# A change to a kernel

A Trainium2 kernel in Tile. Each change is traced through the code before it is run; then its result is given, and at the end why.

## The inputs

From the reference program:

~~~python
D_MODEL = 2048
BATCH = 1
SEQ = 256
DEPTH = 1
HEAD_DIM = 128
NSA_HEADS = 8
NSA_KV_HEADS = 2
SB_HEADS = 8
ROT_DIM = HEAD_DIM // 4
ROPE_THETA = 500000.0
CMP_LEN = 32
CMP_STRIDE = 16
SEL_LEN = 64
SEL_TOPN = 16
WINDOW = 512
FORCE_BONUS = 1000.0
QBLOCK = 128
SEL_QBLOCK = 32
MEM_LEN = 256
X_HEADS = 4
N_GROUPS = 4
EXPERTS_PER_GROUP = 8
N_EXPERTS = N_GROUPS * EXPERTS_PER_GROUP
D_EXPERT = 512
TOPK_IN_GROUP = 2
EPS = 1e-6
NSA_Q_W = NSA_HEADS * HEAD_DIM
NSA_KV_W = NSA_KV_HEADS * HEAD_DIM
SB_W = SB_HEADS * HEAD_DIM
X_W = X_HEADS * HEAD_DIM
IN_SIZES = (NSA_Q_W,) + (NSA_KV_W,) * 6 + (3 * NSA_HEADS, SB_W, SB_W, SB_W, D_MODEL, D_MODEL)
IN_WIDTH = sum(IN_SIZES)
kernel_name = "hybrid_nsa_stickbreak_hmoe_block"
~~~

The reference program's inputs, by name, type and shape:

~~~text
x: float32 [1, 256, 2048]
mem: float32 [1, 256, 2048]
positions: int32 [1, 256]
g_mix: float32 [1, 2048]
w_in: float32 [1, 2048, 9752]
cmp_pe_k: float32 [1, 32, 128]
cmp_w1_k: float32 [1, 4096, 128]
cmp_w2_k: float32 [1, 128, 128]
cmp_pe_v: float32 [1, 32, 128]
cmp_w1_v: float32 [1, 4096, 128]
cmp_w2_v: float32 [1, 128, 128]
w_br_nsa: float32 [1, 1024, 2048]
w_br_sb: float32 [1, 1024, 2048]
w_o: float32 [1, 2048, 2048]
g_cross: float32 [1, 2048]
g_mem: float32 [1, 2048]
w_cq: float32 [1, 2048, 512]
w_ck: float32 [1, 2048, 512]
w_cv: float32 [1, 2048, 512]
w_co: float32 [1, 512, 2048]
g_moe: float32 [1, 2048]
w_rg: float32 [1, 2048, 4]
b_rg: float32 [1, 4]
w_re: float32 [1, 2048, 32]
b_re: float32 [1, 32]
w_eg: float32 [1, 4, 8, 2048, 512]
w_eu: float32 [1, 4, 8, 2048, 512]
w_ed: float32 [1, 4, 8, 512, 2048]
g_final: float32 [2048]
~~~

## The kernel

This version passes the check below. Parts that the changes do not touch are left out, as marked.

~~~python
import math
from collections import deque
from contextlib import ExitStack
import numpy as np
import concourse.bass as bass
import concourse.tile as tile
from concourse import mybir
from concourse._compat import with_exitstack
F32 = mybir.dt.float32
F32R = mybir.dt.float32r
BF = mybir.dt.bfloat16
I32 = mybir.dt.int32
AF = mybir.ActivationFunctionType
OP = mybir.AluOpType
AX = mybir.AxisListType
P = 128
D = 2048
T = 256
NEG = -1e30
EPS = 1e-6
SCALE = 128.0 ** -0.5
NE = 32
SL = 64
TWO_PI_PARTS = 6
MANUAL = False
def _pi_parts():
    r, parts = 2.0 * math.pi, []
    for _ in range(TWO_PI_PARTS - 1):
        e = math.floor(math.log2(r)) - 5
        c = math.floor(r / 2.0 ** e) * 2.0 ** e
        parts.append(c)
        r -= c
    parts.append(r)
    return parts
_CST = {}
def _constants():
    p = np.arange(P)[:, None]
# ... lines 38 to 48 left out
    for i in range(2):
        t = p + i * P
        parts.append((f"cmpb{i}", np.where((blk < 15) & (16 * blk + 31 <= t), 0.0, NEG)))
    parts.append(("vis", np.concatenate([(p >= 31).astype(np.float32), np.ones((P, 1))], 1)))
    parts.append(("iota", np.broadcast_to(np.concatenate([np.arange(SL), np.arange(SL)]), (P, 2 * SL))))
    inv = np.float32(500000.0) ** (-np.arange(16, dtype=np.float32) * np.float32(2.0 / 32))
    parts.append(("inv", np.broadcast_to(inv, (P, 16))))
    s = np.zeros((P, 32))
    s[np.arange(P), np.arange(P) % 32] = 1.0
    parts.append(("fold", s))
    parts.append(("desc", np.broadcast_to(64.0 - np.arange(8), (P, 8))))
    off = 0
    for n, a in parts:
# ... lines 62 to 64 left out
_CST_ARRAY = _constants()
class Pump:
    def __init__(self, banks):
        self.queue, self.active, self.done = deque(), [], set()
        self.banks, self.width = banks, 2
    def add(self, gen, name=None):
        self.queue.append((gen, name))
    def now(self, gen, name=None):
        self.active.insert(0, (gen, name, True))
    def step(self):
        while self.queue and sum(not x[2] for x in self.active) < self.width:
            self.active.append((*self.queue.popleft(), False))
        for it in list(self.active):
            try:
                next(it[0])
            except StopIteration:
                self.active.remove(it)
                self.done.add(it[1])
    def until(self, *names):
        for _ in range(4000):
            if all(n in self.done for n in names):
                return
            self.step()
        raise RuntimeError(f"never done: {names}")
    def wait(self, *names):
        while not all(n in self.done for n in names):
            yield
    def take(self, n=1):
        while self.banks < n:
            yield
        self.banks -= n
    def give(self, n=1):
        self.banks += n
@with_exitstack
def tile_block(ctx: ExitStack, tc: tile.TileContext, A, out, stop=None, dbg=None):
    nc = tc.nc
    mm = nc.tensor.matmul
    V, S = nc.vector, nc.scalar
    manual = ctx.enter_context(ExitStack())
    if MANUAL:
        manual.enter_context(tc.manual_schedule())
    cst = ctx.enter_context(tc.tile_pool(name="cst", bufs=1))
    big = ctx.enter_context(tc.tile_pool(name="big", bufs=22))
    wpool = ctx.enter_context(tc.tile_pool(name="wpool", bufs=6))
    ps = ctx.enter_context(tc.tile_pool(name="ps", bufs=4, space=bass.MemoryType.PSUM))
    sm = ctx.enter_context(tc.tile_pool(name="sm", bufs=4))
    rt = ctx.enter_context(tc.tile_pool(name="rt", bufs=1))
    att_stack, whl_stack = ExitStack(), ExitStack()
    att = att_stack.enter_context(tc.tile_pool(name="att", bufs=2))
    whl = whl_stack.enter_context(tc.tile_pool(name="whl", bufs=2, side="right"))
    pump = Pump(4)
    def a4(shape, dt, name):
        return big.tile(shape, dt, name=name, tag="a4")
    def wload(ap, pool=None):
        t = (pool or wpool).tile(list(ap.shape), F32, name="w", tag="w")
        nc.sync.dma_start(t, ap)
        return t
    def tap(name, ap):
        if dbg is not None and "d_" + name in dbg:
            nc.sync.dma_start(dbg["d_" + name], ap)
    def psum(tag, name="pt"):
        return ps.tile([P, 512], F32, name=name, tag=tag)
    def tok(i):
        return slice(i * P, (i + 1) * P)
    def split(hi, lo, src, scale=None):
        if scale is None:
            S.copy(hi, src)
            V.tensor_tensor(lo, src, hi.bitcast(F32), op=OP.subtract)
        else:
            S.activation(hi, src, AF.Copy, scale=scale)
            V.scalar_tensor_tensor(lo, src, scale, hi.bitcast(F32), op0=OP.mult, op1=OP.subtract)
    gains = cst.tile([P, 4, 16], F32, name="gains")
    nc.gpsimd.dma_start(gains, A["gains"])
    ct = cst.tile([P, _CST_ARRAY.shape[1]], F32, name="ct")
    nc.gpsimd.dma_start(ct, A["cst"])
    pos_i = cst.tile([P, 2], I32, name="pos_i")
    nc.gpsimd.dma_start(pos_i, A["pos"])
    gw = a4([P, 16, 24], F32, "gw")
    nc.gpsimd.dma_start(gw, A["w_g"])
    peT = cst.tile([P, 2, 32], F32, name="peT")
    nc.gpsimd.dma_start(peT, A["peT"])
    w2 = cst.tile([P, 2, P], F32, name="w2")
    nc.gpsimd.dma_start(w2, A["w2"])
    wr = cst.tile([P, 16, 36], F32, name="wr")
    nc.gpsimd.dma_start(wr, A["w_r"])
    br = cst.tile([P, 36], F32, name="br")
    nc.gpsimd.dma_start(br, A["b_r"].to_broadcast([P, 36]))
    def C(n):
        o, w = _CST[n]
        return ct[:, o:o + w]
    ident = C("ident")
    every = range(4)
    order = [A["w_in"][s, q] for s in (0, 1, 4, 2, 3, 5, 6, 7, 8, 9, 10, 11, 12, 13, 14) for q in every]
    order += [A["w_bra"][s, q] for s in every for q in range(2)]
    for s in every:
        order += [A["w_in"][15 + s, q] for q in every] + [A["w_brb"][s, q] for q in range(2)]
    order += [A["w_o"][s, q] for s in every for q in every]
    for n in ("w_cq", "w_ck", "w_cv"):
        order += [A[n][q] for q in every]
    order += [A["w_co"][s] for s in every]
    st = {"used": 0, "split": 0}
    halves, raw = {}, {}
    def split_next():
        n = st["split"]
        if n >= 2 * len(order):
            return
        st["split"] += 1
        c, hh = divmod(n, 2)
        if hh == 0:
            raw[c] = wload(order[c])
        wh = whl.tile([P, 2, 512], F32R, name="wh")
        wl = whl.tile([P, 2, 512], F32R, name="wl")
        split(wh, wl, raw[c][:, 2 * hh:2 * hh + 2])
        halves[n] = (wh, wl)
    def next_half():
        n = st["used"]
        st["used"] += 1
        while st["split"] <= n + 1 and st["split"] < 2 * len(order):
            split_next()
        return halves.pop(n)
    count = [0]
    def slab(nq, L, finish, name, pre=None, steps=1):
        if count[0] >= 2:
            pump.until(f"slab{count[0] - 2}")
        acc = [psum("acc", "acc") for _ in range(2)]
        for q in range(nq):
            if pre:
                pre(q)
            for hh in range(2):
                wh, wl = next_half()
                hi, lo = L[q]
                for jj in range(2):
                    j = 2 * hh + jj
                    first, last = q + j == 0, 4 * q + j == 4 * nq - 1
                    for i in range(2):
                        mm(acc[i], hi[:, j, tok(i)], wh[:, jj], start=first, stop=False)
                        mm(acc[i], hi[:, j, tok(i)], wl[:, jj], start=False, stop=False)
                        mm(acc[i], lo[:, j, tok(i)], wh[:, jj], start=False, stop=last)
                    for _ in range(steps):
                        pump.step()
        me = f"slab{count[0]}"
        count[0] += 1
        def run():
            yield from finish(acc)
            pump.done.add(me)
        pump.now(run(), name)
    def rstd_of(ss, name, keep):
        v = sm.tile([P, 2], F32, name="rv")
        V.tensor_scalar(v, ss, 1.0 / D, EPS, op0=OP.mult, op1=OP.add)
        r = keep.tile([P, 2], F32, name=name)
        S.activation(r, v, AF.Ln)
        S.activation(r, r, AF.Exp, scale=-0.5)
        t = sm.tile([P, 2], F32, name="rt")
        V.tensor_tensor(t, r, r, op=OP.mult)
        V.tensor_tensor(t, t, v, op=OP.mult)
        V.tensor_scalar(t, t, -0.5, 1.5, op0=OP.mult, op1=OP.add)
        V.tensor_tensor(r, r, t, op=OP.mult)
        return r
    def rows(key):
        return [wload(A[key][h]) for h in range(2)]
    def row_stats(tiles, name, res):
        ss = sm.tile([P, 2, 2], F32, name="ss")
        for h in range(2):
            for i in range(2):
                junk = att.tile([P, 1024], BF, name="junk", bufs=1)
                S.activation(junk, tiles[h][:, i], AF.Square, accum_out=ss[:, i, h:h + 1])
                yield
        s2 = sm.tile([P, 2], F32, name="s2")
        V.tensor_reduce(out=s2, in_=ss, axis=AX.X, op=OP.add)
        yield
        res[name] = rstd_of(s2, name, cst)
    R = {}
    identb = cst.tile([P, P], BF, name="identb")
    causb = cst.tile([P, P], BF, name="causb")
    strb = cst.tile([P, P], BF, name="strb")
    cmpb = cst.tile([P, 2, 16], BF, name="cmpb")
    cosx = cst.tile([P, 2, 32], F32, name="cosx")
    sinx = cst.tile([P, 2, 32], F32, name="sinx")
    def tables():
        V.tensor_copy(identb, ident)
        V.tensor_copy(causb, C("causal"))
        V.tensor_copy(strb, C("strict"))
        for i in range(2):
            V.tensor_copy(cmpb[:, i], C(f"cmpb{i}"))
        yield
        pos_f = sm.tile([P, 2], F32, name="pos_f")
        V.tensor_copy(pos_f, pos_i)
        ang = sm.tile([P, 2, 16], F32, name="ang")
        for i in range(2):
            V.tensor_scalar(ang[:, i], C("inv"), pos_f[:, i:i + 1], None, op0=OP.mult)
        yield
        nrot = sm.tile([P, 2, 16], F32, name="nrot")
        V.tensor_scalar(nrot, ang, 1.0 / (2.0 * math.pi), None, op0=OP.mult)
        V.tensor_scalar(nrot, nrot, 12582912.0, 12582912.0, op0=OP.add, op1=OP.subtract)
        for c in _pi_parts():
            V.scalar_tensor_tensor(ang, nrot, -float(c), ang, op0=OP.mult, op1=OP.add)
            yield
        V.tensor_scalar(ang, ang, 3.1415925, -3.1415925, op0=OP.min, op1=OP.max)
        S.activation(sinx[:, :, 16:32], ang, AF.Sin)
        V.tensor_scalar(sinx[:, :, 0:16], sinx[:, :, 16:32], -1.0, None, op0=OP.mult)
        S.activation(ang, ang, AF.Abs)
        V.tensor_scalar(ang, ang, -1.0, math.pi / 2, op0=OP.mult, op1=OP.add)
        S.activation(cosx[:, :, 0:16], ang, AF.Sin)
        V.tensor_copy(cosx[:, :, 16:32], cosx[:, :, 0:16])
    def scales():
        yield from row_stats(R["x_rows"], "rx", R)
        R["rxs"] = cst.tile([P, 2], F32, name="rxs")
        V.tensor_scalar(R["rxs"], R["rx"], SCALE, None, op0=OP.mult)
        R["nrx"] = cst.tile([P, 2], F32, name="nrx")
        V.tensor_scalar(R["nrx"], R["rx"], -1.0, None, op0=OP.mult)
    def natural(acc, scale, n=512):
        nat = att.tile([P, 512], F32, name="nat")
        S.activation(nat[:, :n], acc, AF.Copy, scale=scale)
        return nat
    def rope(nat, i, nh):
        x = nat[:, :nh * P].rearrange("p (h d) -> p h d", h=nh)
        t1 = att.tile([P, 4, 32], F32, name="rope1")
        t2 = att.tile([P, 4, 32], F32, name="rope2")
        cb = cosx[:, i, None, :].to_broadcast([P, nh, 32])
        V.tensor_tensor(t1[:, :nh], x[:, :, 0:32], cb, op=OP.mult)
        for a, b in ((0, 16), (16, 0)):
            sb = sinx[:, i, None, a:a + 16].to_broadcast([P, nh, 16])
            V.tensor_tensor(t2[:, :nh, a:a + 16], x[:, :, b:b + 16], sb, op=OP.mult)
        V.tensor_tensor(x[:, :, 0:32], t1[:, :nh], t2[:, :nh], op=OP.add)
    def to_T(nat, n, dst, i):
        yield from pump.take()
        tp = psum("att", "tp")
        for x in range(n):
            nc.tensor.transpose(tp[:, tok(x)], nat[:, tok(x)], ident)
        yield
        V.tensor_copy(dst[:, :, tok(i)], tp[:, :n * P].rearrange("p (h t) -> p h t", h=n))
        pump.give()
    kvcT = a4([P, 4, T], F32, "kvcT")
    def fin_kvc(acc):
        yield from pump.wait("scales", "tables")
        for i in range(2):
            nat = natural(acc[i], R["rx"][:, i:i + 1])
            yield
            rope(nat, i, 2)
            yield
            yield from to_T(nat, 4, kvcT, i)
    kcT = cst.tile([P, 2, 16], F32, name="kcT")
    vc = cst.tile([16, 2, P], F32, name="vc")
    def compress():
        hid = []
        for b in range(2):
            xb = a4([P, 32, 32], F32, "xb")
            nc.gpsimd.memset(xb, 0.0)
            yield from pump.wait("kvc")
            for kv in range(2):
                src = kvcT[:, 2 * b + kv].rearrange("p (c l) -> p l c", l=16)
                for a in range(2):
                    V.tensor_tensor(xb[:, 16 * a:16 * a + 16, kv * 16:kv * 16 + 15], src[:, :, a:a + 15],
                                    peT[:, b, 16 * a:16 * a + 16, None].to_broadcast([P, 16, 15]), op=OP.add)
                yield
            yield from pump.take()
            hp = psum("att", "hp")
            for h in range(2):
                w = att.tile([P, 16, P], F32, name="PT1", tag="PT1", bufs=1)
                nc.gpsimd.dma_start(w, A["w1"][b, h])
                for ll in range(16):
                    l = 16 * h + ll
                    j = l % 4
                    mm(hp[32 * j:32 * j + 32, :P], xb[:, l], w[:, ll], start=l < 4, stop=l >= 28)
                yield
            hs = att.tile([P, P], F32, name="hs")
            V.tensor_copy(hs, hp[:, :P])
            yield
            ht = hp[:, P:]
            mm(ht[:, :32], hs, C("fold"), start=True, stop=True)
            yield
            e = sm.tile([P, 32], F32, name="he")
            S.activation(e, ht[:, :32], AF.Exp, scale=-1.0)
            V.tensor_scalar(e, e, 1.0, None, op0=OP.add)
            V.reciprocal(e, e)
            hd = sm.tile([P, 32], F32, name="hd")
            V.tensor_tensor(hd, ht[:, :32], e, op=OP.mult)
            pump.give()
            hid.append(hd)
            yield
        yield from pump.take()
        kp = psum("att", "kp")
        mm(kp[:, :32], w2[:, 0], hid[0], start=True, stop=True)
        V.tensor_copy(kcT.rearrange("p a b -> p (a b)"), kp[:, :32])
        for kv in range(2):
            mm(kp[:16, 128 + kv * P:128 + (kv + 1) * P], hid[1][:, kv * 16:kv * 16 + 16], w2[:, 1], start=True, stop=True)
        V.tensor_copy(vc.rearrange("p a b -> p (a b)"), kp[:16, 128:128 + 2 * P])
        pump.give()
    kswT = a4([P, 4, T], F32, "kswT")
    vsw = a4([P, 2, 512], F32, "vsw")
    def fin_kv(c):
        def fin(acc):
            yield from pump.wait("scales", "tables")
            for i in range(2):
                nat = natural(acc[i][:, :256], R["rx"][:, i:i + 1], 256)
                S.activation(vsw[:, i, c * 256:c * 256 + 256], acc[i][:, 256:], AF.Copy, scale=R["rx"][:, i:i + 1])
                yield
                rope(nat, i, 2)
                yield
                yield from to_T(nat, 2, kswT[:, 2 * c:2 * c + 2], i)
        return fin
    def fin_T(dst, scale, roped):
        def fin(acc):
            for i in range(2):
                nat = natural(acc[i], R[scale][:, i:i + 1])
                yield
                if roped:
                    rope(nat, i, 4)
                    yield
                yield from to_T(nat, 4, dst, i)
        return fin
    def fin_nat(dst, scale):
        def fin(acc):
            for i in range(2):
                S.activation(dst[:, i], acc[i], AF.Copy, scale=R[scale][:, i:i + 1])
                yield
        return fin
    gn = cst.tile([P, 2, 24], F32, name="gn")
    def head_gates():
        gs = a4([P, 16, 64], F32R, "gs")
        nc.gpsimd.memset(gs.bitcast(F32), 0.0)
        split(gs[:, :, 0:24], gs[:, :, 32:56], gw)
        yield
        yield from pump.take()
        gp = psum("att", "gp")
        for k in range(16):
            for x in range(2):
                mm(gp[:64, :T], gs[:, k], XL[k // 4][x][:, k % 4], start=k + x == 0, stop=k + x == 16)
        yield
        gc = att.tile([64, T], F32, name="gc", bufs=1)
        S.copy(gc, gp[:64, :T])
        yield
        for i in range(2):
            mm(gp[:, 256 + 32 * i:288 + 32 * i], gc[:, tok(i)], C("fold")[:64], start=True, stop=True)
        yield
        for i in range(2):
# ... lines 401 to 404 left out
    OA = [(a4([P, 4, T], F32R, "oh"), a4([P, 4, T], F32R, "ol")) for _ in range(2)]
    QN = [None, None]
    unit = {}
    def cmp_part(kv, i):
        h0 = kv * 4
        yield from pump.wait("compress", "head_gates", f"q{kv}")
        yield from pump.take()
        cp = psum("att", "cp")
        cv = cp[:, :64].rearrange("p (h c) -> p h c", h=4)
        for hh in range(4):
            mm(cv[:, hh], QN[kv][:, hh, tok(i)], kcT[:, kv], start=True, stop=False)
            mm(cv[:, hh], identb, cmpb[:, i], start=False, stop=True)
        yield
        m = sm.tile([P, 4], F32, name="cm")
        V.tensor_reduce(out=m, in_=cv, axis=AX.X, op=OP.max, negate=True)
        pc = sm.tile([P, 4, 16], F32, name="pc")
        V.tensor_tensor(pc, cv, m[:, :, None].to_broadcast([P, 4, 16]), op=OP.add)
        pump.give()
        S.activation(pc, pc, AF.Exp)
        yield
        den = sm.tile([P, 4], F32, name="cden")
# ... lines 426 to 428 left out
        V.scalar_tensor_tensor(den, den, C("vis")[:, i:i + 1], gsel, op0=OP.mult, op1=OP.mult)
        V.tensor_tensor(pc, pc, den[:, :, None].to_broadcast([P, 4, 16]), op=OP.mult)
        yield
        yield from pump.take()
        pct = psum("att", "pct")
        for hh in range(4):
            nc.tensor.transpose(pct[:16, tok(hh)], pc[:, hh], ident)
        yield
        pcT = att.tile([16, 512], F32, name="pcT")
# ... lines 438 to 440 left out
    def sel_head(kv, i, hh):
        n, nb, h = (i + 1) * P, 2 * (i + 1), kv * 4 + hh
        qT = QN[kv]
        yield from pump.wait(f"q{kv}", "kv0", "kv1", "head_gates")
        if hh == 0:
            yield from pump.wait(("pv", kv - 1, i) if kv else "compress")
            unit[kv, i, "PT"] = att.tile([P, nb, 4, P], F32, name=f"PT{i}", tag=f"PT{i}", bufs=1)
        PT = unit[kv, i, "PT"]
        yield from pump.take()
        sp = psum("att", "sp")
        sv = sp[:, :2 * n].rearrange("p (b s) -> p b s", b=2)
        mm(sv, qT[:, hh, tok(i)], kswT[:, kv:4:2, :n], start=True, stop=False)
        mm(sv[:, :, i * P:], identb, causb[:, None, :].to_broadcast([P, 2, P]), start=False, stop=True)
        yield
        m = sm.tile([P, 2], F32, name="m")
        V.tensor_reduce(out=m, in_=sv, axis=AX.X, op=OP.max, negate=True)
        pn = att.tile([P, 2, T], F32, name="pn", bufs=3)
        den = sm.tile([P, 2], F32, name="den")
# ... lines 459 to 469 left out
        for x in range(nb):
            b, j = divmod(x, i + 1)
            nc.tensor.transpose(tp[:, tok(x)], pn[:, b, tok(j)], ident)
        yield
        S.copy(PT[:, :, hh], tp[:, :nb * P].rearrange("p (x t) -> p x t", x=nb))
        pump.give()
    def pv_part(kv, i):
        nb = 2 * (i + 1)
        yield from pump.wait(("cmp", kv, i), *((kv, i, hh) for hh in range(4)))
        yield from pump.take()
        PT = unit[kv, i, "PT"]
        o = psum("att", "o")
        mm(o, vc[:, kv], unit[kv, i, "pcT"], start=True, stop=False)
        for x in range(nb):
            b, j = divmod(x, i + 1)
            mm(o, vsw[:, j, b * 256 + kv * P:b * 256 + kv * P + P], PT[:, x], start=False, stop=x == nb - 1)
        yield
        oh, ol = OA[kv]
        split(oh[:, :, tok(i)], ol[:, :, tok(i)], o.rearrange("p (h t) -> p h t", h=4))
        pump.give()
    def add_nsa(kv):
        for i in range(2):
            pump.add(cmp_part(kv, i), ("cmp", kv, i))
            for hh in range(4):
                pump.add(sel_head(kv, i, hh), (kv, i, hh))
            pump.add(pv_part(kv, i), ("pv", kv, i))
    OB = [None, None]
    KQV = [None, None]
    def sb_pair(g, pr):
        yield from pump.wait(f"sk{g}", f"sq{g}", f"sv{g}")
        kT, qT, v = KQV[g]
        yield from pump.take(2)
        if pr == 0:
            OB[g] = (a4([P, 4, T], F32R, "oh"), a4([P, 4, T], F32R, "ol"))
        Z, E, AT = [], [], []
        for x in range(2):
            hh = 2 * pr + x
            z = psum("att", "z")
            mm(z[:, 0:T], kT[:, hh, 0:P], qT[:, hh], start=True, stop=True, skip_group_check=True)
            mm(z[:, 0:P], identb, strb, start=False, stop=True, skip_group_check=True)
            mm(z[:, T:T + P], kT[:, hh, P:T], qT[:, hh, P:T], start=False, stop=True, skip_group_check=True)
            mm(z[:, T:T + P], identb, strb, start=False, stop=True, skip_group_check=True)
            Z.append(z)
        yield
        for x in range(2):
            E.append(att.tile([P, 384], F32, name="sbe"))
            S.activation(E[x], Z[x][:, :384], AF.Abs)
        yield
        for x in range(2):
            S.activation(E[x], E[x], AF.Exp, scale=-1.0)
        yield
        for x in range(2):
            S.activation(E[x], E[x], AF.Ln, bias=1.0)
        yield
        for x in range(2):
            V.scalar_tensor_tensor(E[x], Z[x][:, :384], 0.0, E[x], op0=OP.max, op1=OP.add)
        yield
        for x in range(2):
            mm(Z[x][:, :384], C("lneg"), E[x], start=False, stop=True, skip_group_check=True)
            mm(Z[x][:, P:T], C("nones"), E[x][:, T:], start=False, stop=True, skip_group_check=True)
        yield
        for x in range(2):
            AT.append(att.tile([P, 384], F32, name="sba"))
            S.activation(AT[x], Z[x][:, :384], AF.Exp)
        pump.give(2)
        yield
        yield from pump.take()
        o = psum("att", "o")
        ov = o.rearrange("p (h t) -> p h t", h=2)
        for x in range(2):
            hh = 2 * pr + x
            mm(ov[:, x], v[:, 0, tok(hh)], AT[x][:, :T], start=True, stop=False, skip_group_check=True)
            mm(ov[:, x, P:], v[:, 1, tok(hh)], AT[x][:, T:], start=False, stop=True, skip_group_check=True)
        yield
        oh, ol = OB[g]
        split(oh[:, 2 * pr:2 * pr + 2], ol[:, 2 * pr:2 * pr + 2], ov)
        pump.give()
    XL, raw_x = [], []
    def load_xT(key):
        for q in range(4):
            t = wpool.tile([P, 4, T], F32, name="w", tag="w")
            raw_x.append((t, A[key][q]))
    def split_xT(q, gi, L):
        t, src = raw_x[q]
        hi, lo = a4([P, 4, T], F32R, "xhi"), a4([P, 4, T], F32R, "xlo")
        for j in range(4):
            k = 4 * q + j
            split(hi[:, j], lo[:, j], t[:, j], gains[:, gi, k:k + 1])
        L.append((hi, lo))
    def pre_x(q):
        if q == 0:
            for r in range(2):
                t = wpool.tile([P, 4, T], F32, name="w", tag="w")
                nc.sync.dma_start(t, A["xT"][r])
                raw_x.append((t, None))
            split_xT(0, 0, XL)
        if q < 3:
            if q < 2:
                t = wpool.tile([P, 4, T], F32, name="w", tag="w")
                nc.sync.dma_start(t, A["xT"][q + 2])
                raw_x.append((t, None))
        if q > 0:
            split_xT(q, 0, XL)
        if q == 2:
            R["x_rows"] = rows("x_nat")
            pump.add(tables(), "tables")
            pump.add(scales(), "scales")
    slab(4, XL, fin_kvc, "kvc", pre=pre_x)
    pump.add(compress(), "compress")
    slab(4, XL, fin_kv(0), "kv0")
    pump.add(head_gates(), "head_gates")
    slab(4, XL, fin_kv(1), "kv1")
    for kv in range(2):
        QN[kv] = a4([P, 4, T], F32, "qT")
        slab(4, XL, fin_T(QN[kv], "rxs", True), f"q{kv}")
        add_nsa(kv)
    for g in range(2):
        KQV[g] = (a4([P, 4, T], F32, "kT"), a4([P, 4, T], F32, "qT"), a4([P, 2, 512], F32, "v"))
        slab(4, XL, fin_T(KQV[g][0], "rx", False), f"sk{g}")
        slab(4, XL, fin_T(KQV[g][1], "rxs", False), f"sq{g}")
        slab(4, XL, fin_nat(KQV[g][2], "rx"), f"sv{g}")
        for pr in range(2):
            pump.add(sb_pair(g, pr), ("sb", g, pr))
    def fin_gate(dst):
        def fin(acc):
            for i in range(2):
                S.activation(dst[:, i], acc[i], AF.Sigmoid, scale=R["rx"][:, i:i + 1])
            yield
        return fin
    GA = []
    for s in every:
        GA.append(a4([P, 2, 512], F32, "ga"))
        slab(4, XL, fin_gate(GA[s]), f"ga{s}")
    pump.until(("pv", 0, 0), ("pv", 0, 1), ("pv", 1, 0), ("pv", 1, 1))
    def fin_ya(s):
        def fin(acc):
            for i in range(2):
                V.tensor_tensor(GA[s][:, i], GA[s][:, i], acc[i], op=OP.mult)
            yield
        return fin
    for s in every:
        slab(2, OA, fin_ya(s), f"ya{s}")
    pump.until(*(("sb", g, pr) for g in range(2) for pr in range(2)))
    ML = []
    def fin_yb(s, gb):
        def fin(acc):
            mh, ml = a4([P, 4, T], F32R, "mh"), a4([P, 4, T], F32R, "ml")
            ML.append((mh, ml))
            for i in range(2):
                V.tensor_tensor(gb[:, i], gb[:, i], acc[i], op=OP.mult)
# ... lines 620 to 625 left out
                yield
                split(mh[:, :, tok(i)], ml[:, :, tok(i)], tp.rearrange("p (h t) -> p h t", h=4))
                pump.give()
                yield
        return fin
    for s in every:
        gb = a4([P, 2, 512], F32, "gb")
        slab(4, XL, fin_gate(gb), f"gb{s}")
        slab(2, OB, fin_yb(s, gb), f"yb{s}")
    X1, CL = [], []
    ss1 = cst.tile([P, 2, 4], F32, name="ss1")
    def squares(xr, ss, s):
        for i in range(2):
            junk = att.tile([P, 1024], BF, name="junk", bufs=1)
            S.activation(junk[:, :512], xr[:, i], AF.Square, accum_out=ss[:, i, s:s + 1])
    def turn(xr, pr):
        tp = psum("att", "tp").rearrange("p (a t) -> p a t", a=2)
        for a in range(2):
            for i in range(2):
                nc.tensor.transpose(tp[:, a, tok(i)], xr[:, i, tok(2 * pr + a)], ident)
        return tp
    def fin_o(s, xr):
        def fin(acc):
# ... lines 649 to 651 left out
            ch, cl = a4([P, 4, T], F32R, "ch"), a4([P, 4, T], F32R, "cl")
            for pr in range(2):
                yield from pump.take()
                tp = turn(xr, pr)
                yield
                for a in range(2):
                    j = 2 * pr + a
                    split(ch[:, j], cl[:, j], tp[:, a], gains[:, 1, 4 * s + j:4 * s + j + 1])
                pump.give()
            CL.append((ch, cl))
            squares(xr, ss1, s)
        return fin
    pre_o = lambda q: pump.until(f"yb{q}")
    for s in every:
        xr = a4([P, 2, 512], F32, "x1")
        nc.gpsimd.dma_start(xr, A["x_slab"][s])
        X1.append(xr)
        slab(4, ML, fin_o(s, xr), f"o{s}", pre=pre_o if s == 0 else None)
    MX, kmT, vm = [], a4([P, 4, T], F32, "kmT"), a4([P, 2, 512], F32, "vm")
    qcT = a4([P, 4, T], F32, "qcT")
    def mem_T():
        raw_x.clear()
        for q in range(4):
            t = wpool.tile([P, 4, T], F32, name="w", tag="w")
            nc.sync.dma_start(t, A["memT"][q])
            raw_x.append((t, None))
        R["m_rows"] = rows("mem_nat")
        for q in range(4):
            hi, lo = a4([P, 4, T], F32R, "xhi"), a4([P, 4, T], F32R, "xlo")
            MX.append((hi, lo))
            for j in range(4):
                k = 4 * q + j
                split(hi[:, j], lo[:, j], raw_x[q][0][:, j], gains[:, 2, k:k + 1])
                yield
            pump.done.add(f"mx{q}")
        yield from row_stats(R["m_rows"], "rm", R)
    def x_scale():
        s2 = sm.tile([P, 2], F32, name="s2")
        V.tensor_reduce(out=s2, in_=ss1, axis=AX.X, op=OP.add)
        yield
        r1 = rstd_of(s2, "r1", cst)
        R["r1s"] = cst.tile([P, 2], F32, name="r1s")
        V.tensor_scalar(R["r1s"], r1, SCALE, None, op0=OP.mult)
    def fin_cq(acc):
        yield from x_scale()
        yield from fin_T(qcT, "r1s", False)(acc)
    def fin_ck(acc):
        yield from pump.wait("mem")
        yield from fin_T(kmT, "rm", False)(acc)
    pump.add(mem_T(), "mem")
    slab(4, CL, fin_cq, "cq", pre=lambda q: pump.until(f"o{q}"))
    slab(4, MX, fin_ck, "ck", pre=lambda q: pump.until(f"mx{q}"))
    OC = (a4([P, 4, T], F32R, "oh"), a4([P, 4, T], F32R, "ol"))
    def cross(hh):
        yield from pump.wait("cq", "ck")
        yield from pump.take()
        sp = psum("att", "sp").rearrange("p (i s) -> p i s", i=2)
        for i in range(2):
            mm(sp[:, i], qcT[:, hh, tok(i)], kmT[:, hh], start=True, stop=True)
        yield
        m = sm.tile([P, 2], F32, name="m")
        V.tensor_reduce(out=m, in_=sp, axis=AX.X, op=OP.max, negate=True)
        pn = att.tile([P, 2, T], F32, name="pn", bufs=3)
        den = sm.tile([P, 2], F32, name="den")
        for i in range(2):
            S.activation(pn[:, i], sp[:, i], AF.Exp, bias=m[:, i:i + 1], accum_out=den[:, i:i + 1])
        pump.give()
        yield
        V.reciprocal(den, den)
        for i in range(2):
            V.tensor_scalar(pn[:, i], pn[:, i], den[:, i:i + 1], None, op0=OP.mult)
        yield
        yield from pump.take()
        tp = psum("att", "tp").rearrange("p (j t) -> p j t", j=2)
        for j in range(2):
            for i in range(2):
                nc.tensor.transpose(tp[:, j, tok(i)], pn[:, i, tok(j)], ident)
        yield
        if hh == 0:
            unit["x"] = att.tile([P, 4, 2, T], F32, name="PT1", tag="PT1", bufs=1)
        pT = unit["x"][:, hh]
        V.tensor_copy(pT, tp)
        pump.give()
        yield from pump.wait("cv")
        yield from pump.take()
        o = psum("att", "o")
        for j in range(2):
            mm(o[:, :T], vm[:, j, tok(hh)], pT[:, j], start=j == 0, stop=j == 1)
        yield
        split(OC[0][:, hh], OC[1][:, hh], o[:, :T])
        pump.give()
    pump.width = 4
    for hh in range(4):
        pump.add(cross(hh), ("x", hh))
    slab(4, MX, fin_nat(vm, "rm"), "cv")
    pump.until(*(("x", hh) for hh in range(4)))
    ss2 = cst.tile([P, 2, 4], F32, name="ss2")
    pump.banks -= 1
    lp = psum("att", "lp")
    X2 = X1
    def fin_co(s):
        xr = X2[s]
        def fin(acc):
            for i in range(2):
                V.tensor_tensor(xr[:, i], xr[:, i], acc[i], op=OP.add)
            yield
            nt = a4([P, 4, T], F32, "nt")
            for pr in range(2):
                yield from pump.take()
                tp = turn(xr, pr)
                yield
                V.tensor_tensor(nt[:, 2 * pr:2 * pr + 2], tp,
                                gains[:, 3, 4 * s + 2 * pr:4 * s + 2 * pr + 2, None].to_broadcast([P, 2, T]), op=OP.mult)
                pump.give()
            squares(xr, ss2, s)
            yield
            for j in range(4):
                k = 4 * s + j
                for i in range(2):
                    mm(lp[:, i * 36:i * 36 + 36], nt[:, j, tok(i)], wr[:, k], start=k + i == 0, stop=k == 15,
                       skip_group_check=True)
        return fin
    for s in every:
        slab(1, [OC], fin_co(s), f"co{s}")
    pump.until(*(f"co{s}" for s in every))
    s2 = sm.tile([P, 2], F32, name="s2")
    V.tensor_reduce(out=s2, in_=ss2, axis=AX.X, op=OP.add)
    r2 = rstd_of(s2, "r2", cst)
    def r_(shape, name):
        return rt.tile(shape, F32, name=name)
    def bc(ap, axis, shape):
        return ap.unsqueeze(axis).to_broadcast(shape)
    lg = r_([P, 2, 36], "lg")
    V.tensor_tensor(lg, lp[:, :72].rearrange("p (i e) -> p i e", i=2), bc(r2, 2, [P, 2, 36]), op=OP.mult)
    V.tensor_tensor(lg, lg, bc(br, 1, [P, 2, 36]), op=OP.add)
    def first_max(src, n, name):
        m = r_([P, 2], name + "m")
        V.tensor_reduce(out=m, in_=src, axis=AX.X, op=OP.max)
        q = r_([P, 2, n], name + "q")
        V.tensor_tensor(q, src, bc(m, 2, [P, 2, n]), op=OP.is_equal)
        dsc = bc(C("desc")[:, :n], 1, [P, 2, n])
        V.tensor_tensor(q, q, dsc, op=OP.mult)
        f = r_([P, 2], name + "f")
        V.tensor_reduce(out=f, in_=q, axis=AX.X, op=OP.max)
        V.tensor_tensor(q, dsc, bc(f, 2, [P, 2, n]), op=OP.is_equal)
        return m, q
# ... lines 798 to 831 left out
    rk = psum("acc", "rk")
    mm(rk[:, 0:32], C("before"), sel[:, 0], start=True, stop=True)
    mm(rk[:, 32:64], C("ones"), sel[:, 0], start=True, stop=False)
    mm(rk[:, 32:64], C("before"), sel[:, 1], start=False, stop=True)
    for i in range(2):
        mm(rk[:, 64:96], C("ones"), sel[:, i], start=i == 0, stop=i == 1)
    most = r_([P, 1], "most")
    V.tensor_reduce(out=most, in_=rk[:, 64:96], axis=AX.X, op=OP.max)
    most_i = rt.tile([P, 1], I32, name="most_i")
    V.tensor_copy(most_i, most)
    slot = r_([P, 2, 32], "slot")
    V.scalar_tensor_tensor(slot, rk[:, :64].rearrange("p (i e) -> p i e", i=2), 1.0, sel, op0=OP.add, op1=OP.mult)
    V.tensor_scalar(slot, slot, -1.0, None, op0=OP.add)
    if stop == "front":
        for s in every:
            nc.sync.dma_start(dbg["x2"][:, :, s], X2[s])
        nc.sync.dma_start(dbg["lg"], lg)
        nc.sync.dma_start(dbg["comb"], comb)
        nc.sync.dma_start(dbg["slot"], slot)
        att_stack.close()
        whl_stack.close()
# ... lines 853 to 855 left out
    mo = ctx.enter_context(tc.tile_pool(name="mo", bufs=2))
    wleft = ctx.enter_context(tc.tile_pool(name="wleft", bufs=3))
    wright = ctx.enter_context(tc.tile_pool(name="wright", bufs=2, side="right"))
    YS = [a4([P, 2, 512], F32, "y") for _ in every]
    slots = [wpool] * 6 + [wleft] * 3 + [wright] * 2
    loaded = [0]
    def wnext(ap):
        p = slots[loaded[0] % len(slots)]
        loaded[0] += 1
        return wload(ap, p)
    XT = {}
    def gather_unit(g, u):
        if u == 0:
# ... lines 869 to 873 left out
            XT[g] = ([], pg_)
        q, pr = divmod(u, 2)
        L, pg_ = XT[g]
        if pr == 0:
            L.append(a4([P, 4, T], F32, "xt"))
        gp = psum("att", "gx").rearrange("p (a t) -> p a t", a=2)
        for a in range(2):
            j = 2 * pr + a
            for i in range(2):
                mm(gp[:, a], X2[q][:, i, tok(j)], pg_[:, i].rearrange("p e s -> p (e s)"), start=i == 0, stop=i == 1)
        V.tensor_tensor(L[q][:, 2 * pr:2 * pr + 2], gp,
                        gains[:, 3, 4 * q + 2 * pr:4 * q + 2 * pr + 2, None].to_broadcast([P, 2, T]), op=OP.mult)
    def scatter(first, pT, ds, s):
        for i in range(2):
            yp = psum("att", "yp")
            mm(yp, pT[:, i], ds, start=True, stop=True)
            V.tensor_tensor(YS[s][:, i], (X2 if first else YS)[s][:, i], yp, op=OP.add)
    for u in range(8):
        gather_unit(0, u)
    bg, pend = deque(), deque()
    for p in range(NE // 2):
# ... lines 895 to 897 left out
        pcm = mo.tile([P, 2, 2, SL], F32, name="pcm")
# ... lines 899 to 903 left out
        H = []
        pT = mo.tile([P, 2, P], F32, name="pT")
        for x in range(2):
            e = 2 * p + x
            es = slice((e % 4) * SL, (e % 4) * SL + SL)
            L = XT[g][0]
# ... lines 910 to 936 left out
            h = mo.tile([P, 4, SL], F32, name="h", bufs=3)
            S.activation(h, tp[:, :, :SL], AF.Silu)
            V.tensor_tensor(h, h, tp[:, :, SL:], op=OP.mult)
            H.append(h)
        for s in every:
            wd = [wnext(A["w_ed"][2 * p + x, s]) for x in range(2)]
# ... lines 943 to 949 left out
            S.copy(ds, dd)
            pend.append((p == 0, pT, ds, s))
            if s:
                scatter(*pend.popleft())
# ... lines 954 to 956 left out
    with tc.If(full > SL):
        over = mo.tile([P, 2, 32], F32, name="over")
        V.tensor_scalar(over, slot, float(SL), None, op0=OP.is_ge)
        V.tensor_tensor(over, over, comb, op=OP.mult)
        dg = mo.tile([P, 2, P], F32, name="pT")
        for i in range(2):
            V.tensor_scalar(dg[:, i], ident, r2[:, i:i + 1], None, op0=OP.mult)
        XA = []
        for q in range(4):
            xt = a4([P, 4, T], F32, "xt")
            for j in range(4):
                gp = psum("att", "gx")
# ... lines 969 to 972 left out
        with tc.For_i(0, NE, 1) as e:
            co = mo.tile([P, 2], F32, name="co")
# ... lines 975 to 977 left out
            for q in range(4):
                for b, key in enumerate(("w_eg", "w_eu")):
                    w = wpool.tile([P, 4, 512], F32, name="w", tag="w")
# ... lines 981 to 984 left out
            HT = []
# ... lines 986 to 995 left out
            for s in every:
                w = wpool.tile([P, 4, 512], F32, name="w", tag="w")
# ... lines 998 to 1006 left out
    ss3 = rt.tile([P, 2, 4], F32, name="ss3")
# ... lines 1008 to 1011 left out
    s2 = sm.tile([P, 2], F32, name="s2")
# ... lines 1013 to 1018 left out
_IN_ORDER = [1024, 1536, 0, 512, 2048, 3608, 2584, 4632, 4120, 3096, 5144] + [5656 + 512 * s for s in range(8)]
def layout(inputs):
    f = {k: np.asarray(v) for k, v in inputs.items()}
    cc = np.ascontiguousarray
    def slabs(w, cols):
        k = w.shape[0] // 512
        return np.stack([cc(w[:, c:c + 512].reshape(k, 4, P, 512).transpose(0, 2, 1, 3)) for c in cols])
    def halves(x):
        return cc(x.reshape(2, P, 2, 1024).transpose(2, 1, 0, 3))
    def tr(x):
        return cc(x.T.reshape(4, 4, P, T).transpose(0, 2, 1, 3))
    x, mem, w_in = f["x"][0], f["mem"][0], f["w_in"][0]
    every = range(0, D, 512)
    A = {
# ... lines 1033 to 1055 left out
def kernel(**inputs):
    import concourse.bacc as _bacc
    from concourse.bass_utils import run_bass_kernel_spmd as _run
    arrays = layout(inputs)
    nc = _bacc.Bacc("TRN2", target_bir_lowering=False, num_devices=1)
    A = {n: nc.dram_tensor("in_" + n, a.shape, mybir.dt.from_np(a.dtype), kind="ExternalInput").ap()
         for n, a in arrays.items()}
    out = nc.dram_tensor("out", (2, P, D), F32, kind="ExternalOutput").ap()
    with tile.TileContext(nc) as tc:
        tile_block(tc, A, out)
    r = _run(nc, [{"in_" + n: a for n, a in arrays.items()}], core_ids=[0])
    return r.results[0]["out"].reshape(1, T, D)
~~~

## The check

Each version is built for the chip and then run in the instruction-level simulator with its race detector on. The run must end, and the outputs must be finite and agree with the reference within bounds. A version can fail by a data race, a semaphore race, a deadlock, NaN or inf, wrong values, a read of memory that it has not written, or a refusal by the build. The simulator fills memory that was never written with NaN and refuses most reads of bytes that still belong to an earlier tile. Tile gives a tile its slot at its first write; tiles of one tag take their slots in the order in which the code first writes them, while other ready work may be reordered; a deadlock over slots is found when the kernel is built. The race detector takes semaphore waits and drains, with what follows from them, as order. Queue order serves between TensorE's matmuls and transposes, except in the row-tile case below; on another engine it does not order a compute instruction's write after an earlier compute instruction's read, whatever the distance. It also counts as data races, when nothing orders them, two engines on one PSUM bank and 32-partition quadrant, reads included; two matmuls from different row tiles of one tiling mode into one bank and quadrant; and two Pool instructions in which different Q7 cores both read or both write the same 16 partitions, the cores being counted from each operand's start partition. A wait on an engine's compute instruction covers its earlier compute instructions. Most reads of SBUF or PSUM bytes last written under another tensor's name are refused, padding included.

## Change 1, to the kernel above

~~~diff
--- before.py
+++ after.py
@@ -22,7 +22,7 @@
 NE = 32
 SL = 64
 TWO_PI_PARTS = 6
-MANUAL = False
+MANUAL = True
 def _pi_parts():
     r, parts = 2.0 * math.pi, []
     for _ in range(TWO_PI_PARTS - 1):
@@ -134,21 +134,21 @@
             S.activation(hi, src, AF.Copy, scale=scale)
             V.scalar_tensor_tensor(lo, src, scale, hi.bitcast(F32), op0=OP.mult, op1=OP.subtract)
     gains = cst.tile([P, 4, 16], F32, name="gains")
-    nc.gpsimd.dma_start(gains, A["gains"])
     ct = cst.tile([P, _CST_ARRAY.shape[1]], F32, name="ct")
-    nc.gpsimd.dma_start(ct, A["cst"])
     pos_i = cst.tile([P, 2], I32, name="pos_i")
-    nc.gpsimd.dma_start(pos_i, A["pos"])
-    gw = a4([P, 16, 24], F32, "gw")
-    nc.gpsimd.dma_start(gw, A["w_g"])
+    gw = att.tile([P, 16, 24], F32, name="gw", tag="sba")
     peT = cst.tile([P, 2, 32], F32, name="peT")
-    nc.gpsimd.dma_start(peT, A["peT"])
     w2 = cst.tile([P, 2, P], F32, name="w2")
-    nc.gpsimd.dma_start(w2, A["w2"])
     wr = cst.tile([P, 16, 36], F32, name="wr")
-    nc.gpsimd.dma_start(wr, A["w_r"])
     br = cst.tile([P, 36], F32, name="br")
-    nc.gpsimd.dma_start(br, A["b_r"].to_broadcast([P, 36]))
+    def load_small():
+        nc.sync.dma_start(ct, A["cst"])
+        nc.sync.dma_start(pos_i, A["pos"])
+        nc.sync.dma_start(peT, A["peT"])
+        nc.sync.dma_start(w2, A["w2"])
+        nc.sync.dma_start(gw, A["w_g"])
+        nc.sync.dma_start(wr, A["w_r"])
+        nc.sync.dma_start(br, A["b_r"].to_broadcast([P, 36]))
     def C(n):
         o, w = _CST[n]
         return ct[:, o:o + w]
@@ -170,7 +170,7 @@
             return
         st["split"] += 1
         c, hh = divmod(n, 2)
-        if hh == 0:
+        if c not in raw:
             raw[c] = wload(order[c])
         wh = whl.tile([P, 2, 512], F32R, name="wh")
         wl = whl.tile([P, 2, 512], F32R, name="wl")
@@ -220,11 +220,11 @@
         V.tensor_scalar(t, t, -0.5, 1.5, op0=OP.mult, op1=OP.add)
         V.tensor_tensor(r, r, t, op=OP.mult)
         return r
-    def rows(key):
-        return [wload(A[key][h]) for h in range(2)]
-    def row_stats(tiles, name, res):
+    def row_stats(tiles, name, res, key):
         ss = sm.tile([P, 2, 2], F32, name="ss")
         for h in range(2):
+            tiles.append(wload(A[key][h]))
+            yield
             for i in range(2):
                 junk = att.tile([P, 1024], BF, name="junk", bufs=1)
                 S.activation(junk, tiles[h][:, i], AF.Square, accum_out=ss[:, i, h:h + 1])
@@ -267,7 +267,7 @@
         S.activation(cosx[:, :, 0:16], ang, AF.Sin)
         V.tensor_copy(cosx[:, :, 16:32], cosx[:, :, 0:16])
     def scales():
-        yield from row_stats(R["x_rows"], "rx", R)
+        yield from row_stats(R["x_rows"], "rx", R, "x_nat")
         R["rxs"] = cst.tile([P, 2], F32, name="rxs")
         V.tensor_scalar(R["rxs"], R["rx"], SCALE, None, op0=OP.mult)
         R["nrx"] = cst.tile([P, 2], F32, name="nrx")
@@ -321,7 +321,7 @@
             hp = psum("att", "hp")
             for h in range(2):
                 w = att.tile([P, 16, P], F32, name="PT1", tag="PT1", bufs=1)
-                nc.gpsimd.dma_start(w, A["w1"][b, h])
+                nc.sync.dma_start(w, A["w1"][b, h])
                 for ll in range(16):
                     l = 16 * h + ll
                     j = l % 4
@@ -497,6 +497,8 @@
     KQV = [None, None]
     def sb_pair(g, pr):
         yield from pump.wait(f"sk{g}", f"sq{g}", f"sv{g}")
+        if g or pr:
+            yield from pump.wait(("sb", g, 0) if pr else ("sb", 0, 1))
         kT, qT, v = KQV[g]
         yield from pump.take(2)
         if pr == 0:
@@ -529,7 +531,7 @@
             mm(Z[x][:, P:T], C("nones"), E[x][:, T:], start=False, stop=True, skip_group_check=True)
         yield
         for x in range(2):
-            AT.append(att.tile([P, 384], F32, name="sba"))
+            AT.append(att.tile([P, 384], F32, name="sba", tag="sba"))
             S.activation(AT[x], Z[x][:, :384], AF.Exp)
         pump.give(2)
         yield
@@ -544,36 +546,45 @@
         oh, ol = OB[g]
         split(oh[:, 2 * pr:2 * pr + 2], ol[:, 2 * pr:2 * pr + 2], ov)
         pump.give()
-    XL, raw_x = [], []
-    def load_xT(key):
-        for q in range(4):
-            t = wpool.tile([P, 4, T], F32, name="w", tag="w")
-            raw_x.append((t, A[key][q]))
-    def split_xT(q, gi, L):
-        t, src = raw_x[q]
-        hi, lo = a4([P, 4, T], F32R, "xhi"), a4([P, 4, T], F32R, "xlo")
+    XL = []
+    def xT_tile(key, q):
+        t = wpool.tile([P, 4, T], F32, name="w", tag="w")
+        nc.sync.dma_start(t, A[key][q])
+        return t
+    def xT_split(t, q, gi, L):
+        L.append((a4([P, 4, T], F32R, "xhi"), a4([P, 4, T], F32R, "xlo")))
         for j in range(4):
             k = 4 * q + j
-            split(hi[:, j], lo[:, j], t[:, j], gains[:, gi, k:k + 1])
-        L.append((hi, lo))
+            split(L[q][0][:, j], L[q][1][:, j], t[:, j], gains[:, gi, k:k + 1])
+            yield
+    nc.sync.dma_start(gains, A["gains"])
+    xt = [xT_tile("xT", 0)]
+    raw[0] = wpool.tile([P, 4, 512], F32, name="w", tag="w")
+    for hh in range(2):
+        nc.sync.dma_start(raw[0][:, 2 * hh:2 * hh + 2], order[0][:, 2 * hh:2 * hh + 2])
+    for q in range(1, 4):
+        xt.append(xT_tile("xT", q))
+        raw[q] = wload(order[q])
+    w0 = [(whl.tile([P, 2, 512], F32R, name="wh"), whl.tile([P, 2, 512], F32R, name="wl")) for _ in range(2)]
+    for j, _ in enumerate(xT_split(xt[0], 0, 0, XL)):
+        n, jj = divmod(j, 2)
+        split(w0[n][0][:, jj], w0[n][1][:, jj], raw[0][:, j])
+    halves[0], halves[1] = w0
+    st["split"] = 2
+    def x_rest():
+        for q in range(1, 4):
+            yield from xT_split(xt[q], q, 0, XL)
     def pre_x(q):
         if q == 0:
-            for r in range(2):
-                t = wpool.tile([P, 4, T], F32, name="w", tag="w")
-                nc.sync.dma_start(t, A["xT"][r])
-                raw_x.append((t, None))
-            split_xT(0, 0, XL)
-        if q < 3:
-            if q < 2:
-                t = wpool.tile([P, 4, T], F32, name="w", tag="w")
-                nc.sync.dma_start(t, A["xT"][q + 2])
-                raw_x.append((t, None))
-        if q > 0:
-            split_xT(q, 0, XL)
+            pump.now(x_rest(), "x_rest")
+        if q == 1:
+            load_small()
+            R["x_rows"] = []
+            pump.now(tables(), "tables")
         if q == 2:
-            R["x_rows"] = rows("x_nat")
-            pump.add(tables(), "tables")
-            pump.add(scales(), "scales")
+            pump.now(scales(), "scales")
+        while len(XL) <= q:
+            pump.step()
     slab(4, XL, fin_kvc, "kvc", pre=pre_x)
     pump.add(compress(), "compress")
     slab(4, XL, fin_kv(0), "kv0")
@@ -670,21 +681,15 @@
     MX, kmT, vm = [], a4([P, 4, T], F32, "kmT"), a4([P, 2, 512], F32, "vm")
     qcT = a4([P, 4, T], F32, "qcT")
     def mem_T():
-        raw_x.clear()
+        nxt = xT_tile("memT", 0)
         for q in range(4):
-            t = wpool.tile([P, 4, T], F32, name="w", tag="w")
-            nc.sync.dma_start(t, A["memT"][q])
-            raw_x.append((t, None))
-        R["m_rows"] = rows("mem_nat")
-        for q in range(4):
-            hi, lo = a4([P, 4, T], F32R, "xhi"), a4([P, 4, T], F32R, "xlo")
-            MX.append((hi, lo))
-            for j in range(4):
-                k = 4 * q + j
-                split(hi[:, j], lo[:, j], raw_x[q][0][:, j], gains[:, 2, k:k + 1])
-                yield
+            cur = nxt
+            if q < 3:
+                nxt = xT_tile("memT", q + 1)
+            yield from xT_split(cur, q, 2, MX)
             pump.done.add(f"mx{q}")
-        yield from row_stats(R["m_rows"], "rm", R)
+        R["m_rows"] = []
+        yield from row_stats(R["m_rows"], "rm", R, "mem_nat")
     def x_scale():
         s2 = sm.tile([P, 2], F32, name="s2")
         V.tensor_reduce(out=s2, in_=ss1, axis=AX.X, op=OP.add)
~~~

### Trace

1. The diff, hunk by hunk.
 - `MANUAL` becomes True, so `tc.manual_schedule()` is entered.
 - The small DMAs other than that of `gains` move into `load_small` on `nc.sync`; `gw` moves from tag a4 to att tag `sba`.
 - `split_next` loads when `c not in raw`.
 - `row_stats` loads its own two `w` tiles.
 - `scales` passes a key; the `w1` DMA moves to sync.
 - `sb_pair` waits for the previous pair; its `AT` tag `sba` is now explicit.
 - The first x and weight tiles are issued before slab 0; `x_rest` and a new `pre_x` appear.
 - `mem_T` loads one tile ahead.

2. `gw` in `sba`. 16*24 = 384 fp32 equals the [P, 384] `AT` tile. Can `AT` take its slot before `head_gates` reads it? `sb_pair` is queued behind all NSA units, whose `cmp_part` and `sel_head` wait for "head_gates", with width 2. The read is emitted first. Closed.

3. Who writes the constants before they are read? `gains` is loaded before `xT_split(xt[0], ...)`. In `pre_x(1)`, `load_small()` precedes `pump.now(tables(), "tables")`, and `compress`, `head_gates` and the router come later. `ident = C("ident")` is only a view. Closed.

4. `XL` by hand. `XL[0]` is complete before slab 0, because the `enumerate` drains all four j. `x_rest` advances once per step and q=0 has four steps, so `XL[1]` has j 0..3 at q=1. After 8 steps `XL[2]` is complete, after 12 `XL[3]`. The `while len(XL) <= q` loop never needs to step. Every `hi[:, j]` is written before its matmul. Closed.

5. `halves`: `st["split"] = 2` with halves 0 and 1 filled. At n=1, `split_next` makes half 2 in `whl` (bufs 2), after half 0's matmuls were emitted. `raw[0]` to `raw[3]` exist, so `order[4]` is the next load. Closed.

6. Tag `w`, 6 slots: xt0, raw0, xt1, raw1, xt2, raw2 fill them; xt3 and raw3 come next, before any split in the code. Do they hang? On separate queues, sync waits on xt3 while ScalarE and VectorE split xt0 and raw0, whose DMAs and `gains` were issued earlier. These splits need nothing behind xt3, so per-engine order has no cycle. A schedule that held one total order over all engines would stick here; the printed lines do not settle that.

7. `sbe` and `sba` in `sb_pair`: two pairs interleaved would have put four `sbe` tiles in two slots; the new wait serialises them. Slot pressure on a4: from the start of slab kv0 (16 steps each), `sk1`'s kT is written near step 129 and `ga0` near 177, while serial pairs of about 9 steps end near 181. When `ga0` is written only XL 8, OA 4, KQV[1] 3, OB 4 and GA need slots, under 22. Closed.

8. `MANUAL` has one more effect: each engine's instructions stay in emission order, which is what the name and the change's added pair waits point to. With that order kept, a slot wait at a queue's head blocks everything behind it. Where does a first write wait for an accessor emitted later? `cross` is the candidate: `pump.width = 4`, four crosses, but `pn = att.tile([P, 2, T], F32, name="pn", bufs=3)`.

9. Timing of `cross`. Is "mem" done by then? `mem_T` needs about 24 steps, and cq plus ck give at least 32, so yes. `fin_ck` starts with slab cv: step 1 natural, step 2 transposes, step 3 copy and the next natural, step 4 transposes, step 5 copy, and "ck" is done. It sits at the front of `active`, so all four crosses pass their wait in step 5. `fin_ck` has given its bank back, so 4 banks serve four `take()` calls, and all four emit `sp`. In step 6 all four emit the max and `S.activation(pn[:, i], sp[:, i], AF.Exp, ...)`. Step 7 emits `V.reciprocal` and `V.tensor_scalar(pn...)`; step 8 emits the transposes.

10. Slots at step 6: pn0, pn1 and pn2 take the three. pn3's Exp, on ScalarE, must wait for one to be released. The earliest release needs that pn's `tensor_scalar` (VectorE, step 7) and transposes (TensorE, step 8), all emitted later. Does VectorE reach that `tensor_scalar`?

11. Slab cv runs two steps per half: half 2 has steps 5 and 6, half 3 has 7 and 8. Between steps 6 and 7, `next_half()` for half 3 calls `split_next()` for half 4 (`order` has more chunks, so it does not return early). That emits `S.copy(hi, src)` on ScalarE, behind pn3's Exp, and `V.tensor_tensor(lo, src, hi.bitcast(F32), ...)` on VectorE, which reads that `hi`. Step 7's reciprocals and `tensor_scalar` stand behind this `lo` on VectorE.

12. The cycle: Exp of pn3 waits for the release of pn0; that needs `tensor_scalar` of pn0; it stands behind `lo` of half 4; `lo` waits for `S.copy` of `hi`; that stands behind the Exp of pn3. With pn1 or pn2 in place of pn0 the chain is the same, as their `tensor_scalar` is also in step 7. Free scheduling could issue the `tensor_scalar` ahead of `lo`; kept order cannot.

13. The rest: `mem_T` now holds two `w` tiles, with `L[q]` appended before use, and `mx{q}` is marked after its four splits. `row_stats` appends before reading. `w1` on sync waits for matmuls emitted earlier. No earlier fault in these; left-out lines are not judged.

14. Weighing: data paths and initial writes close. The kept emission order meets a three-slot `pn` pool with four lockstep crosses, and VectorE and ScalarE then wait on each other. A total order would stick even sooner, at xt3. Both lead to a slot deadlock, expected at the build. The remaining doubt is how strictly the manual mode keeps order.

Verdict before the run: it deadlocks (chance of passing: 17 in 100).

### Result

The version deadlocked.

~~~text
DeadlockException: Deadlock detected!
Tile w_6167 (needed by I-6168, InstDMACopy from kernel.py::120) is waiting for a slot of tag 'w' (without tag= or offset=, a tile's tag is its name) of pool 'wpool' (bufs=6); all of that tag's slots are held by w_5609, w_5680, w_5714, w_5774, w_5818, w_5887.
Tile pn_5605 (needed by I-5607, InstActivation from kernel.py::722) is waiting for a slot of tag 'pn' (without tag= or offset=, a tile's tag is its name) of pool 'att' (bufs=3); all of that tag's slots are held by pn_5587, pn_5593, pn_5599.
If the tiles on a line above must be live at the same time, raise bufs= for their tag or give some of them another tag.
  line 1069, in kernel: with tile.TileContext(nc) as tc:
~~~

## Trying a fix

Steps 9 to 12 found it: pn_5605 is the fourth cross's `pn`; pn_5587, pn_5593 and pn_5599 hold `bufs=3`. The six held `w` tiles, w_5609 first, and the waiting w_6167 follow from that blockage. Three crosses at once suffice, without another 2 KiB slot in SBUF.

~~~diff
--- before.py
+++ after.py
@@ -746,5 +746,5 @@
         split(OC[0][:, hh], OC[1][:, hh], o[:, :T])
         pump.give()
-    pump.width = 4
+    pump.width = 3
     for hh in range(4):
         pump.add(cross(hh), ("x", hh))
~~~

The fourth `cross` now starts only when an earlier one has finished, so the transposes that release a `pn` slot are emitted before its Exp. The first three fit the three slots and fewer than four banks, and none waits for the fourth. No space is added. The `pump.until` after slab cv steps the fourth to its end. The remaining risk is a later deadlock or race in the partly unprinted expert section under kept emission order. Chance of passing: 77 in 100.

The patched version passed the check.

The run confirms that three crosses at once are enough under kept order, and that no second fault stops the checked build; it was not run on a chip. The patch cures the fault. It gives up the fourth cross's overlap with the first three. `bufs=4` on both `pn` lines is another place to mend; it was not run, and its 2 KiB may not fit. The pass does not test the `lo` link alone.

## Why change 1 failed

The rule comes from how Tile hands out slots: when all slots of its tag are held, a first write waits until the last use of one of the tiles that hold them. With `MANUAL = True` each engine's instructions apparently keep emission order, so at least one holder's last use must not stand behind the waiting write, directly or through another engine.

Before the change `MANUAL = False` let other ready work be reordered, so the `tensor_scalar` and the transposes that free a slot could go ahead of the next half's `lo`. The same width and `bufs=3` did no harm then.

On a chip. The build stops while the instructions are being ordered, so no program exists and nothing reaches a chip.

The trace in hindsight. The verdict was right: steps 8 to 12 decided it, from four crosses on three `pn` slots to the loop through `S.copy` and `lo`. The message confirms the full `pn` tag, and the patched version's pass confirms that three crosses at once avoid the deadlock; neither shows the `lo` link by itself. Step 14's conditional, "A total order would stick even sooner, at xt3", concerns one order over all engines. The build got past xt3 to `pn`, so such an order is not what ran, and step 6's open point is settled.

To carry over. When a Tile kernel is switched to `tc.manual_schedule()`, count for each tag how many tiles are first written before the first one's last use is emitted. Where the count exceeds `bufs=`, check whether the last use of every tile that then holds a slot stands behind the waiting write, directly or through another engine; if so, it deadlocks. The `w` tiles of step 6 exceed their six slots before any split is emitted, and do not hang.
